# A change to a kernel

A Trainium2 kernel in raw Bass. Each change is traced through the code before it is run; then its result is given, and at the end why.

## The inputs

From the reference program:

~~~python
D_MODEL = 1024
BATCH = 1
SEQ = 1024
DEPTH = 1
CHUNK = 64
Q_BLOCK = 128
SPARSE_Q_BLOCK = 64
D_MIX = D_MODEL
A_HEADS = 4
A_QK_DIM = 64
A_V_DIM = 2 * A_QK_DIM
A_WIDTH = A_HEADS * A_V_DIM
A_QK_WIDTH = A_HEADS * 2 * A_QK_DIM
B_HEADS = 8
B_HEAD_DIM = 64
B_WIDTH = B_HEADS * B_HEAD_DIM
IDX_HEADS = 4
IDX_DIM = 64
TOPK_MAX = 256
N_BUCKETS = 32
MAX_DISTANCE = 128
N_BIAS_HEADS = A_HEADS + B_HEADS
EPS = 1e-6
SPLIT_SIZES = (A_QK_WIDTH, A_QK_WIDTH, A_WIDTH, A_WIDTH,
               B_WIDTH, B_WIDTH, B_WIDTH, B_WIDTH,
               IDX_HEADS * IDX_DIM, IDX_DIM, IDX_HEADS)
D_IN_PROJ = sum(SPLIT_SIZES)
kernel_name = "hybrid_diffattn_dsa_streaming_block"
_drawn_inputs = setup_inputs
def setup_inputs(seed: int = 0) -> dict:
    key = jax.random.key(seed)
    ks = jax.random.split(key, 12)
    f32 = jnp.float32
    x = jax.random.normal(ks[0], (BATCH, SEQ, D_MODEL), f32)
    norm_w = 1.0 + 0.01 * jax.random.normal(ks[1], (DEPTH, D_MODEL), f32)
    w_in = jax.random.normal(ks[2], (DEPTH, D_MODEL, D_IN_PROJ), f32) * D_MODEL ** -0.5
    w_out = jax.random.normal(ks[3], (DEPTH, D_MIX, D_MODEL), f32) * D_MIX ** -0.5
    lambda_q1 = 0.1 * jax.random.normal(ks[4], (DEPTH, A_QK_DIM), f32)
    lambda_k1 = 0.1 * jax.random.normal(ks[5], (DEPTH, A_QK_DIM), f32)
    lambda_q2 = 0.1 * jax.random.normal(ks[6], (DEPTH, A_QK_DIM), f32)
    lambda_k2 = 0.1 * jax.random.normal(ks[7], (DEPTH, A_QK_DIM), f32)
    subln_w = 1.0 + 0.01 * jax.random.normal(ks[8], (DEPTH, A_V_DIM), f32)
    rel_bias = 0.5 * jax.random.normal(ks[9], (N_BUCKETS, N_BIAS_HEADS), f32)
    final_norm_w = 1.0 + 0.01 * jax.random.normal(ks[10], (D_MODEL,), f32)
    return {"x": x, "norm_w": norm_w, "w_in": w_in, "w_out": w_out,
            "lambda_q1": lambda_q1, "lambda_k1": lambda_k1,
            "lambda_q2": lambda_q2, "lambda_k2": lambda_k2,
            "subln_w": subln_w, "rel_bias": rel_bias, "final_norm_w": final_norm_w}
def setup_inputs(seed=0):
    import zlib
    import numpy as np
    out = dict(_drawn_inputs(seed))
    spreads = {}
    factors = {'norm_w': 6.452,
     'lambda_k1': 5.597,
     'lambda_q2': 5.953,
     'subln_w': 8.0,
     'final_norm_w': 5.843}
    for name, (base, spread) in spreads.items():
        noise = np.random.default_rng([zlib.crc32(name.encode()), seed]).standard_normal(out[name].shape)
        drawn = base * np.exp(spread * noise) if base else spread * noise
        out[name] = __import__('jax').numpy.asarray(drawn.astype(out[name].dtype))
    for name, factor in factors.items():
        out[name] = (out[name] * factor).astype(out[name].dtype)
    return out
~~~

## The kernel

This version passes the check below. Parts that the changes do not touch are left out, as marked.

~~~python
import math
import concourse.bass as bass
import numpy as np
from concourse import mybir
SEQ, D_MODEL = 1024, 1024
P = 128
CHUNK = 64
TILES = SEQ // P
DB = D_MODEL // P
WIDTH = 512
HALF = 512
HEAD = 64
BLOCKS = WIDTH // P
# ... lines 14 to 50 left out
def build(nc, x, norm_w, w_in, w_out, lambda_q1, lambda_k1, lambda_q2, lambda_k2, subln_w,
# ... lines 52 to 55 left out
    def place(name, shape, dt, at=None):
        size = int(np.prod(shape[1:])) * (2 if dt == bf16 else 4)
        if at is None:
            at = top[0]
            top[0] += (size + 31) // 32 * 32
        return nc.alloc_sbuf_tensor_at(name, shape, dt, offset=at), at
    big_hi, big_hi_at = place("big_hi", [P, DB, SEQ], f32r)
    big_lo, big_lo_at = place("big_lo", [P, DB, SEQ], f32r)
    qT, qT_at = place("qT", [P, BLOCKS, SEQ], f32)
    kT, kT_at = place("kT", [P, BLOCKS, SEQ], f32)
# ... lines 66 to 73 left out
    score, _ = place("score", [P, max(total, TILES * WIDTH)], f32)
    mixB, _ = place("mixB", [P, BLOCKS, SEQ], f32, at=score_at)
# ... lines 76 to 80 left out
    w_lo, _ = place("w_lo", [P, SW, WIDTH], f32r)
    ident, _ = place("ident", [P, P], f32)
    subln, _ = place("subln", [P, P], f32)
    o_tmp, o_tmp_at = place("o_tmp", [P, 4, P], f32)
    sq_junk, _ = place("sq_junk", [P, P], bf16)
    nw, _ = place("nw", [P, DB], f32)
    probs_x, probs_x_at = place("probs_x", [P, 1, SEQ], f32)
    iw, _ = place("iw", [P, TILES * IDX_HEADS], f32)
    small, _ = place("small", [P, 128], f32)
    top8, _ = place("top8", [P, TILES - SEL0, 8], f32)
# ... lines 91 to 93 left out
    qT_r, _ = place("qT_r", [P, BLOCKS, SEQ], f32r, at=qT_at)
    kT_r, _ = place("kT_r", [P, BLOCKS, SEQ], f32r, at=kT_at)
# ... lines 96 to 103 left out
    q_part, _ = place("q_part", [HEAD, HALF], f32r, at=o_tmp_at)
    biasA_hi, biasA_hi_at = place("biasA_hi", [P, A_HEADS, BAND], f32r)
    near_low, _ = place("near_low", [P, 4, BAND], f32, at=biasA_hi_at)
    near_high, _ = place("near_high", [P, 3, BAND], f32)
    NEAR = 7
    biasA_lo, _ = place("biasA_lo", [P, A_HEADS, BAND], f32r, at=bias_at)
    ident_r, _ = place("ident_r", [P, P], f32r)
    k1_low = [place(f"k1_zero_low{b}", [P, SEQ], f32r)[0] for b in range(2)]
    wf_raw, _ = place("wf_raw", [P, 2, WIDTH], f32, at=probs_at + ROW)
    wf_hi, _ = place("wf_hi", [P, 2, WIDTH], f32r, at=probs_at + 3 * ROW)
# ... lines 114 to 120 stand in the diff
    widx_hi, _ = place("widx_hi", [P, DB, IDX_COLS], f32r, at=mixA_at)
    widx_lo, _ = place("widx_lo", [P, DB, IDX_COLS], f32r, at=bias_at)
    iqT, _ = place("iqT", [P, 2, SEQ], f32, at=v_at)
    ikT, _ = place("ikT", [P, SEQ], f32, at=v_at + 8192)
    iwT, _ = place("iwT", [IDX_HEADS, SEQ], f32, at=mask_at)
    relu, _ = place("relu", [P, RELUS, SEQ], f32, at=probs_at)
    table, _ = place("table", [BUCKETS, A_HEADS + B_HEADS], f32, at=probs_at)
    nw8, _ = place("nw8", [DB, P], f32, at=probs_at + 8192)
    sel, _ = place("sel", [BUCKETS, RELS], f32, at=probs_at + 64)
    band, _ = place("band", [A_HEADS + B_HEADS, RELS], f32, at=v_at + 12288)
    mx_hi, _ = place("mx_hi", [P, 2, DB, P], f32r, at=qT_at)
    mx_lo, _ = place("mx_lo", [P, 2, DB, P], f32r, at=qT_at + 8192)
    xres, _ = place("xres", [P, 2, D_MODEL], f32, at=kT_at)
    fw, _ = place("fw", [P, D_MODEL], f32, at=kT_at + 8192)
    y, _ = place("y", [P, 2, D_MODEL], f32, at=v_at)
    y_out, _ = place("y_out", [P, 2, D_MODEL], f32, at=v_at + 8192)
    y_junk, _ = place("y_junk", [P, D_MODEL], bf16, at=kT_at + 12288)
# ... lines 138 to 145 left out
    rsum = small[:, 28:36]
    rinv = small[:, 36:44]
# ... lines 148 to 157 left out
    ctx = ExitStack()
    with ctx:
        def sem(name):
# ... lines 161 to 166 stand in the diff
        def pair(n):
            return psum[:, n * 2 * HALF:(n + 1) * 2 * HALF]
        x_loaded = [sem(f"x_loaded{t}") for t in range(TILES)]
# ... lines 170 to 219 left out
        exp_done = sem("exp_done")
        combined = sem("combined")
        t_ready = sem("t_ready")
# ... lines 223 to 231 stand in the diff
        kh_copied = [sem(f"kh_copied{r}") for r in range(2)]
        split = sem("split")
        rootA = sem("rootA")
# ... lines 235 to 250 left out
        dve_own = sem("dve_own")
        pool_own = sem("pool_own")
        GROUPS = [(IDX_COL, IDX_COLS, "T")]
# ... lines 254 to 257 left out
        before = [0] + [6 + 8 * g for g in range(9)]
        moved = [0] + [n - 6 for n in before[1:]]
        A_GROUPS, B_GROUPS = range(1, 5), range(5, 9)
        CHUNKS = len(GROUPS) * DB
# ... lines 262 to 266 left out
        STEPS = BLOCKS * TILES
        def place_of(ph, s):
            return s // TILES, ORDER[ph][s % TILES]
        quads = {}
        n = 0
        for ph in range(2):
            for s in range(STEPS):
                nb = place_of(ph, s)[1] + 1
# ... lines 275 to 277 left out
                        quads[ph, s].append((n, m, j, min(4, nb - j)))
                        n += 1
        def probs_of(ph, s, m):
# ... lines 281 to 287 stand in the diff
            need = 1 if place_of(u // (2 * STEPS), u // 2 % STEPS)[1] < HALF // P else 2
            first = min(range(S_BANKS[u // (2 * STEPS)] - need + 1), key=lambda k: (max(last[k:k + need]), k))
            score_bank[u], bank_free[u] = first, max(last[first:first + need])
# ... lines 291 to 296 left out
        for q in range(n):
            mover[q] = 1 if q in short else 0
            moves[q] = sum(mover[k] == mover[q] for k in range(q + 1))
        def wait_moved(q):
            nc.tensor.wait_ge(t_moved[mover[q]], moves[q])
        def bank_user(n):
            return max(u for u in range(4 * STEPS)
                       if score_bank[u] <= n < score_bank[u] + (1 if place_of(1, u // 2 % STEPS)[1] < HALF // P else 2))
# ... lines 305 to 310 left out
        def h_bank(n):
            return bank(n if n < DB else 3 + n % DB % 3)
        def idx_cols(half, c):
            return slice(HALF // 2 if half == 0 and c < 2 else half * HALF, (half + 1) * HALF)
        def column_block(t):
            return divmod(t, 2)
        def wait_chunk_used(eng, n):
            g, d = divmod(n, DB)
            if d == DB - 1:
                eng.wait_ge(bank_ready, before[g + 1])
            elif g == Q_GROUP and d % 2 == 1:
# ... lines 322 to 330 left out
        def w_staged(n):
# ... lines 332 to 334 left out
            return w_raw[:, r, :] if n < CHUNKS or r == 0 else w_tail[:, r - 1, :]
# ... lines 336 to 339 left out
        def wait_loaded(eng, n):
            if n in FILLS:
                eng.wait_ge(wf_loaded[n % 2], 16 * ((n - Q0) // 2 + 1))
            else:
                eng.wait_ge(w_loaded[n % SW], 16 * sum(k % SW == n % SW and k not in FILLS for k in range(n + 1)))
# ... lines 345 to 348 left out
        near_units = [2 * s + m for s in range(STEPS) for m in range(2) if place_of(1, s)[1] >= SEL0]
        near_of = {u: k for k, u in enumerate(near_units)}
# ... lines 351 to 355 left out
        def last_step(t):
            return (BLOCKS - 1) * TILES + ORDER[1].index(t)
# ... lines 358 to 362 left out
            return 2 * t + len(pieces(t)) - 1
        def y_bank(t, p, width):
            return bank(4 + 2 * (t % 2) + p)[:, 0:width] if p < 2 else bank(0)[:, 0:width]
# ... lines 366 to 371 stand in the diff
        def _(sp):
            def load_x(t):
                sp.dma_start(xs[:, t, :], x[0, t * P:(t + 1) * P, :]).then_inc(x_loaded[t], 16)
            def load_chunk(n):
                if n in (Q0 + 2, Q0 + 3):
                    wait_split(sp, n - 1)
                elif n == Q0 + 5:
                    wait_split(sp, Q0 + 3)
                elif n >= SW and n not in FILLS:
                    wait_split(sp, same_slot(n))
                if n // DB == Q_GROUP:
                    c, h = divmod(n - Q0, 2)
                    c0 = GROUPS[Q_GROUP][0] + c * P
                    src = w_in[0, h * HALF:(h + 1) * HALF, c0:c0 + P].rearrange("(d p) c -> p d c", p=P)
                    into = wf_loaded[n % 2] if n in FILLS else w_loaded[n % SW]
                    sp.dma_start(w_staged(n).rearrange("p (d c) -> p d c", c=P), src).then_inc(into, 16)
                    return
                if n < CHUNKS:
                    c0, cols, _ = GROUPS[n // DB]
                    d = n % DB
                    src = w_in[0, d * P:(d + 1) * P, c0:c0 + cols]
                else:
                    d, half = divmod(n - CHUNKS, 2)
                    cols = WIDTH
                    src = w_out[0, d * P:(d + 1) * P, half * WIDTH:(half + 1) * WIDTH]
                sp.dma_start(w_staged(n)[:, 0:cols], src).then_inc(w_loaded[n % SW], 16)
            for t in range(TILES):
                load_x(t)
                if t == TILES // 2 - 1:
                    for n in range(SW):
                        load_chunk(n)
            for n in range(SW, DB):
                load_chunk(n)
            sp.dma_start(table[:, :], rel_bias).then_inc(table_loaded, 16)
            sp.dma_start(sel[:, :], selector).then_inc(table_loaded, 16)
            sp.dma_start(subln[:, :], subln_w.to_broadcast([P, P])).then_inc(consts_loaded, 16)
            for k, row in enumerate((lambda_q1, lambda_k1, lambda_q2, lambda_k2)):
                sp.dma_start(lam4[:, k, :], row.to_broadcast([P, HEAD])).then_inc(consts_loaded, 16)
            for n in range(DB, DB + SW):
                load_chunk(n)
            nh = A_HEADS + B_HEADS
            sp.wait_ge(band_out, 1)
            sp.dma_start(bass.AP(compact, 0, [[RELS, nh], [1, RELS]]), band[:, :]).then_inc(band_stored, 16)
            sp.wait_ge(band_stored, 16)
            sp.dma_start(bass.AP(scratch, 0, [[nh * RELS, P], [1, nh * RELS]]),
                         bass.AP(compact, 0, [[0, P], [1, nh * RELS]])).then_inc(band_stored, 16)
            sp.wait_ge(band_stored, 32)
            def load_bias(h):
                sp.dma_start(bias[:, h, :],
                             bass.AP(scratch, h * RELS + P - 1, [[nh * RELS - 1, P], [1, BAND]])
                             ).then_inc(bias_loaded, 16)
            def copy_keys(ph, b):
                _, k0, k1 = stacks[ph][b % 2]
                sp.wait_ge(kh_made, ph * BLOCKS + b + 1)
                sp.dma_start(k0[HEAD:P, :].bitcast(f32), k0[0:HEAD, :].bitcast(f32)).then_inc(kh_copied[b % 2], 16)
                sp.dma_start(k1[0:HEAD, :].bitcast(f32), k1[HEAD:P, :].bitcast(f32)).then_inc(kh_copied[b % 2], 16)
            sp.wait_ge(bank_ready, before[1])
            for h in range(A_HEADS):
                load_bias(h)
            for n in range(DB + SW, Q0 - 2):
                load_chunk(n)
            load_chunk(Q0)
            load_chunk(Q0 + 1)
            load_chunk(Q0 - 2)
            load_chunk(Q0 - 1)
            copy_keys(0, 0)
            copy_keys(0, 1)
            load_chunk(Q0 + 2)
            copy_keys(0, 2)
            load_chunk(Q0 + 3)
            copy_keys(0, 3)
            sp.wait_ge(s_ready, units_before(0, BLOCKS - 1))
            for n in range(Q0 + 4, Q0 + 4 + SW):
                load_chunk(n)
            for h in range(A_HEADS, nh):
                load_bias(h)
            for n in range(Q0 + 4 + SW, CHUNKS):
                load_chunk(n)
            copy_keys(1, 0)
            load_chunk(CHUNKS)
# ... lines 452 to 462 stand in the diff
                         ).then_inc(fw_loaded, 16)
            for t in range(TILES + 1):
                if t < TILES:
                    if t >= 2:
                        sp.wait_ge(y_summed, 2 * t - 2)
                    sp.dma_start(xres[:, t % 2, :], x[0, t * P:(t + 1) * P, :]
                                 ).then_inc(xres_loaded[t % 2], 16)
                if t >= 1:
                    sp.wait_ge(y_scaled[1], t)
                    sp.dma_start(out[0, (t - 1) * P:t * P, CUT:D_MODEL], y_out[:, (t - 1) % 2, CUT:D_MODEL]
                                 ).then_inc(stored[(t - 1) % 2], 16)
            sp.wait_ge(stored[0], 16 * TILES)
            sp.wait_ge(stored[1], 16 * TILES)
        @block.gpsimd
        def _(pool):
# ... lines 478 to 482 left out
            link(pool.memset(ident[:, :], 0.0))
            pool.affine_select(out=ident[:, :], in_=ident[:, :], compare_op=ALU.not_equal, fill=1.0,
                               base=0, pattern=[[-1, P]], channel_multiplier=1).then_inc(consts_made, 1)
            for tile in k1_low:
                pool.memset(tile[0:HEAD, :].bitcast(f32), 0.0)
            pool.wait_ge(x_rstd, 3)
            pool.tensor_scalar(xs[:, 2, :], xs[:, 2, :], rstd[:, 2:3], 0.0, ALU.mult, ALU.add
# ... lines 490 to 496 left out
            def rounded(out, src):
                return pool.tensor_scalar(out, src, 1.0, 0.0, ALU.mult, ALU.add)
            def rest(out, src, high):
                return pool.tensor_tensor(out, src, high.bitcast(f32), ALU.subtract)
            def split_q(ph, b, half):
                c = slice(half * HALF, (half + 1) * HALF)
                q1, k0, _ = stacks[ph][b % 2]
                part = q_part[:, :] if b == 0 else k0[0:HEAD, c]
                link(rounded(q1[HEAD:P, c], qT[HEAD:P, b, c]))
                link(rest(q1[0:HEAD, c], qT[HEAD:P, b, c], q1[HEAD:P, c]))
                link(rounded(part, qT[0:HEAD, b, c]))
                link(rest(qT_r[HEAD:P, b, c], qT[0:HEAD, b, c], part))
                ins = rounded(qT_r[0:HEAD, b, c], qT[0:HEAD, b, c])
                if half == 1:
                    ins.then_inc(split, 1)
                    pool.wait_ge(split, ph * BLOCKS + b + 1)
                else:
                    link(ins)
            def split_k(ph, b, half):
                c = slice(half * HALF, (half + 1) * HALF)
                _, k0, k1 = stacks[ph][b % 2]
                link(rounded(k0[0:HEAD, c], kT[0:HEAD, b, c]))
                link(rounded(k1[HEAD:P, c], kT[HEAD:P, b, c]))
                link(rest(k1_low[b % 2][HEAD:P, c], kT[HEAD:P, b, c], k1[HEAD:P, c]))
                link(rest(kT_r[0:HEAD, b, c], kT[0:HEAD, b, c], k0[0:HEAD, c]))
                ins = pool.memset(kT_r[HEAD:P, b, c].bitcast(f32), 0.0)
                if half == 1:
                    ins.then_inc(kh_made, 1)
                    pool.wait_ge(kh_made, ph * BLOCKS + b + 1)
# ... lines 526 to 564 left out
            for s in range(STEPS):
# ... lines 566 to 569 left out
                pool.wait_ge(o_moved, s + 1)
                pool.tensor_tensor(g, g, o_tmp[:, s % 4, :], ALU.mult).then_inc(o_gated, 1)
# ... lines 572 to 580 left out
                elif s == 14:
                    low(Q0 + 3)
                elif s == STEPS - 4:
                    low(Q0 + 4)
            pool.wait_ge(consts_loaded, 16 * 5)
            link(pool.tensor_scalar(subln[:, :], subln[:, :], 1.0 - LAMBDA_INIT, 0.0, ALU.mult, ALU.add))
            for n in range(Q0 + 5, B_GROUPS[-1] * DB):
                low(n)
                if n // DB in B_GROUPS[1:3] and n % 4 == 2:
# ... lines 590 to 594 left out
                    for s in steps:
                        b, i = place_of(0, s)
                        g = mixA[:, i, b * P:(b + 1) * P]
                        ins = pool.tensor_scalar(g, g, rA[:, s:s + 1], 0.0, ALU.mult, ALU.add)
                    link(ins)
                    for s in steps:
                        b, i = place_of(0, s)
                        g = mixA[:, i, b * P:(b + 1) * P]
                        pool.tensor_tensor(g, g, subln[:, :], ALU.mult).then_inc(mixA_done, 1)
            project_low(1)
            def w_out_parts(n):
                d, half = divmod(n - CHUNKS, 2)
                dst = slice(half * WIDTH, (half + 1) * WIDTH)
                wait_loaded(pool, n)
                pool.tensor_scalar(big_hi[:, d, dst], w_staged(n), 1.0, 0.0, ALU.mult, ALU.add
                                   ).then_inc(wout_hi, 1)
                pool.wait_ge(wout_hi, n - CHUNKS + 1)
                pool.tensor_tensor(big_lo[:, d, dst], w_staged(n),
                                   big_hi[:, d, dst].bitcast(f32), ALU.subtract).then_inc(w_lo_made, 1)
            def near(k):
                s, m = divmod(near_units[k], 2)
                b, i = place_of(1, s)
# ... lines 617 to 630 left out
            for s in range(STEPS):
                b, piece = divmod(s, TILES)
                near_through(NEAR + sum(u < 2 * s for u in near_units))
                if b < 3 and piece < 4:
                    pool.wait_ge(near_made, ahead[0])
                    split_part(1, b + 1, piece)
                elif (b, piece) in OUT_TIMES:
                    n = CHUNKS + OUT_TIMES.index((b, piece))
                    w_out_parts(n)
                    wait_split(pool, n)
            pool.wait_ge(s_ready, 4 * STEPS)
# ... lines 642 to 648 stand in the diff
                pool.tensor_tensor(lo, src, hi.bitcast(f32), ALU.subtract).then_inc(mixBT_split, 1)
            mixB_parts(0)
            for n in range(LATE, CHUNKS + 2 * DB):
# ... lines 652 to 655 left out
        def _(act):
# ... lines 657 to 666 left out
            def high_h(n):
                half, d = divmod(n, DB)
# ... lines 669 to 688 left out
            act.activation(nw[:, :], bank(7)[:, 0:DB], ACT.Copy).then_inc(nw_moved, 1)
# ... lines 690 to 711 left out
            def move(g):
                kind = GROUPS[g][2]
# ... lines 714 to 770 left out
            def move_ik(twin):
                act.wait_ge(bank_ready, 1)
                act.activation(ikT[twin * HEAD:(twin + 1) * HEAD, 0:HALF],
                               bank(IDX_BANKS[0][0])[0:HEAD, :], ACT.Copy).then_inc(idx_moved, 1)
# ... lines 775 to 801 left out
            def exp(ph, s, m):
# ... lines 803 to 813 left out
                act.activation(probs_of(ph, s, m)[:, 0:length], score_of(u, 0, length), ACT.Exp,
                               bias=negmax[:, u % 4:u % 4 + 1], scale=-1.0,
                               accum_out=rsum[:, u % 8:u % 8 + 1]).then_inc(exp_done, 1)
# ... lines 817 to 824 left out
            def finish(s):
                if s >= 1:
                    act.wait_ge(o_squared, s)
                act.wait_ge(o_moved, s + 1)
# ... lines 829 to 832 left out
            for s in range(STEPS + 2):
                qs = quads[0, s - 1] if 1 <= s <= STEPS else []
# ... lines 835 to 864 left out
            for s in range(STEPS + 1):
                qs = quads[1, s - 1] if s >= 1 else []
# ... lines 867 to 901 left out
        def _(pe):
# ... lines 903 to 917 left out
            pe.transpose(bank(7)[:, 0:DB], nw8[:, :], ident[0:DB, 0:DB]).then_inc(nw_turned, 1)
# ... lines 919 to 1039 left out
            def project(g):
                c0, cols, kind = GROUPS[g]
                for d in range(DB):
# ... lines 1043 to 1045 left out
                    for t in range(8):
                        if d == 0 and g == A_GROUPS[0]:
                            pe.wait_ge(idx_relu, (TILES - SEL0) * IDX_HEADS - 3 + t // 2)
                        elif d == 0 and g == B_GROUPS[1]:
                            if t < FILL_BANK:
                                pe.wait_ge(bank_moved, moved[g - 1] + 4 + t + 1)
                            elif t == O_BANK:
                                pe.wait_ge(o_moved, STEPS)
# ... lines 1054 to 1106 left out
            def scores(ph, s, m):
# ... lines 1108 to 1113 left out
                if bank_free[u] >= 0:
                    pe.wait_ge(exp_done, bank_free[u] + 1)
                if s % TILES == 0 and m == 0:
                    pe.wait_ge(kh_made, ph * BLOCKS + b + 1)
                    pe.wait_ge(kh_copied[b % 2], 32 * (ph * BLOCKS // 2 + b // 2 + 1))
                    pe.wait_ge(split, ph * BLOCKS + b + 1)
# ... lines 1120 to 1137 left out
            def turn(ph, s, quad):
                q, m, j, nj = quad
                if ph == 0:
                    pe.wait_ge(combined, s + 1)
                else:
                    pe.wait_ge(exp_done, (STEPS + s) * 2 + m + 1)
                if q >= 2:
                    wait_moved(q - 2)
                p = probs_of(ph, s, m)
                for k in range(nj):
                    ins = pe.transpose(bank(T_BANK + q % 2)[:, k * P:(k + 1) * P],
                                       p[:, (j + k) * P:(j + k + 1) * P], ident[:, :])
                ins.then_inc(t_ready, 1)
            def weigh(s, quad):
                q, m, j, nj = quad
                b, i = place_of(0, s)
                if j == 0 and s >= 1:
                    pe.wait_ge(o_moved, s)
                wait_moved(q)
                for k in range(nj):
                    ins = pe.matmul(bank(O_BANK)[:, 0:P], probsT[0][:, q % 4, k * P:(k + 1) * P],
                                    v[:, j + k, b * P:(b + 1) * P], start=(j + k == 0), stop=(j + k == i))
                ins.then_inc(pv_done, 1)
            def weigh_heads(s, first, second):
                b, i = place_of(1, s)
                j, nj = first[2:]
                if j == 0:
                    pe.wait_ge(o_moved, STEPS + s)
                wait_moved(first[0])
                wait_moved(second[0])
                for k in range(nj):
                    for q, m, _, _ in (first, second):
                        cols = slice(b * P + m * HEAD, b * P + (m + 1) * HEAD)
                        ins = pe.matmul(bank(O_BANK)[m * HEAD:(m + 1) * HEAD, 0:P], v[:, j + k, cols],
                                        probsT[1][:, q % 4, k * P:(k + 1) * P],
# ... lines 1173 to 1183 stand in the diff
                else:
                    pe.wait_ge(mixT_lo, t - 1)
                for c in range(4):
                    ins = pe.transpose(bank(2 * t % 4)[:, c * P:(c + 1) * P], mixA[:, t, c * P:(c + 1) * P],
                                       ident[:, :])
                ins.then_inc(mixT_ready, 1)
            def attend_all():
                scores(0, 0, 0)
                scores(0, 0, 1)
                for s in range(STEPS + 1):
                    t = s - 1
                    qs = quads[0, t] if t >= 0 else []
# ... lines 1196 to 1199 left out
                    if s == STEPS:
                        pe.wait_ge(exp_done, 2 * STEPS)
                        rest_of_query(Q0 + 4, 0)
                    for quad in qs[0:2]:
                        turn(0, t, quad)
# ... lines 1205 to 1210 left out
                    for quad in qs:
                        weigh(t, quad)
            FIRST_TURNS = 10
            def attend_chosen():
                scores(1, 0, 0)
                scores(1, 0, 1)
# ... lines 1217 to 1224 stand in the diff
                    if s == 0:
# ... lines 1226 to 1241 stand in the diff
                    elif s == STEPS:
                        turn_mix(1)
                    for k in range(0, len(qs), 2):
                        weigh_heads(t, qs[k], qs[k + 1])
# ... lines 1246 to 1250 left out
            for t in range(TILES):
                if 2 <= t + 1 < TILES:
                    turn_mix(t + 1)
# ... lines 1254 to 1260 stand in the diff
                        pe.wait_ge(y_summed, 2 * (t - 2) + half + 1)
                    cols = slice(c0, c1)
                    o = y_bank(t, half, c1 - c0)
                    for e in range(DB):
                        if t == 0:
                            wait_split(pe, CHUNKS + 2 * e + half)
                        if e == BLOCKS and half == 0:
                            pe.wait_ge(mixBT_split, t + 1)
                        for k, (a, w) in enumerate(((mx_hi, big_hi), (mx_hi, big_lo), (mx_lo, big_hi))):
# ... lines 1270 to 1273 left out
        def _(dve):
            own = [0]
            def link(ins):
                own[0] += 1
                ins.then_inc(dve_own, 1)
                dve.wait_ge(dve_own, own[0])
            def inverse_root(root, var, done, a):
                link(dve.reciprocal(root, root))
                link(dve.scalar_tensor_tensor(out=a, in0=root, scalar=-0.5, in1=root, op0=ALU.mult, op1=ALU.mult))
                link(dve.tensor_tensor(a, a, var, ALU.mult))
                ins = dve.scalar_tensor_tensor(out=root, in0=a, scalar=1.5, in1=root, op0=ALU.add, op1=ALU.mult)
# ... lines 1285 to 1289 left out
            def low_h(n):
                half, d = divmod(n, DB)
                cols = slice(half * HALF, (half + 1) * HALF)
                dve.wait_ge(hT_hi, n + 1)
                dve.scalar_tensor_tensor(out=big_lo[:, d, cols], in0=h_bank(n), scalar=nw[:, d:d + 1],
                                         in1=big_hi[:, d, cols].bitcast(f32), op0=ALU.mult,
# ... lines 1296 to 1298 left out
            def refine(root, half_var, done):
                link(dve.reciprocal(root, root))
                link(dve.scalar_tensor_tensor(out=t_a[:, 0:1], in0=root, scalar=half_var, in1=root, op0=ALU.mult,
                                              op1=ALU.mult))
                dve.scalar_tensor_tensor(out=root, in0=t_a[:, 0:1], scalar=1.5, in1=root, op0=ALU.add, op1=ALU.mult
                                         ).then_inc(done, 1)
            def norm_one(t):
                dve.wait_ge(x_squared, t + 1)
                dve.tensor_scalar(varx[:, t:t + 1], ssx[:, t:t + 1], -0.5 / D_MODEL, -0.5 * EPS, ALU.mult, ALU.add
# ... lines 1308 to 1312 left out
            def variance(t):
                dve.wait_ge(x_squared, t + 2)
                dve.tensor_scalar(varx[:, t:t + 2], ssx[:, t:t + 2], 1.0 / D_MODEL, EPS, ALU.mult, ALU.add
# ... lines 1316 to 1321 left out
            def scale_x(t, cols=slice(0, D_MODEL)):
                dve.tensor_scalar(xs[:, t, cols], xs[:, t, cols], rstd[:, t:t + 1], None, ALU.mult
# ... lines 1324 to 1346 left out
            def move_iwT(half):
# ... lines 1348 to 1350 left out
                dve.tensor_scalar(iwT[:, cols], o, IDX_SCALE, None, ALU.mult).then_inc(iwT_moved, 1)
# ... lines 1352 to 1398 left out
            dve.tensor_copy(band[:, :], bank(2)[0:nh, P:P + RELS]).then_inc(band_out, 1)
# ... lines 1400 to 1406 left out
            for twin in range(2):
                dve.tensor_copy(ikT[twin * HEAD:(twin + 1) * HEAD, HALF:SEQ],
                                bank(IDX_BANKS[1][0])[0:HEAD, :]).then_inc(ik_moved, 1)
            for n in range(6, EARLY):
                add_idx(n)
            move_iw(range(TILES // 2, TILES), bank(5), 2)
# ... lines 1413 to 1415 left out
            for m in range(2):
                link(dve.tensor_tensor(lam4[:, 2 * m, :], lam4[:, 2 * m, :], lam4[:, 2 * m + 1, :], ALU.mult))
# ... lines 1418 to 1426 left out
            def later(ins):
                own[0] += 1
                ins.then_inc(dve_own, 1)
                return own[0]
            far_done, inverted, factor_done = {}, {}, {}
            def far_min(ph, s, m):
                i = place_of(ph, s)[1]
# ... lines 1434 to 1439 left out
                elif far:
                    least = farmin[:, u % 4:u % 4 + 1]
                    o = score_of(u, 0, far)
                    far_done[u] = later(dve.tensor_tensor_reduce(
                        out=o, in0=o, in1=mask[:, score_off[i]:score_off[i] + far], scale=1.0,
                        scalar=UNSEEN_MIN, op0=ALU.add, op1=ALU.min, accum_out=least))
            def soften(ph, s, m):
                b, i = place_of(ph, s)
# ... lines 1448 to 1452 left out
                if u in far_done:
                    dve.wait_ge(dve_own, far_done[u])
                    least = farmin[:, u % 4:u % 4 + 1]
                o = score_of(u, length - w, length)
                if u >= 4:
                    dve.wait_ge(exp_done, u - 3)
# ... lines 1459 to 1463 left out
                dve.tensor_tensor_reduce(out=o, in0=o, in1=added, scale=1.0,
                                         scalar=least, op0=ALU.add, op1=ALU.min,
                                         accum_out=negmax[:, u % 4:u % 4 + 1]).then_inc(max_ready, 1)
# ... lines 1467 to 1473 stand in the diff
                        dve.wait_ge(t_ready, q + 1)
                        if q >= 4:
                            dve.wait_ge(pv_done, q - 3)
                        dve.tensor_copy(probsT[ph][:, q % 4, 0:nj * P], bank(T_BANK + q % 2)[:, 0:nj * P]
                                        ).then_inc(t_moved[1], 1)
            def factor(s):
                c = 2 * s % 8
                dve.wait_ge(dve_own, inverted[0, s])
                factor_done[s] = later(dve.scalar_tensor_tensor(
                    out=comb_c[:, s % 2:s % 2 + 1], in0=rsum[:, c:c + 1], scalar=neglam,
                    in1=rinv[:, c + 1:c + 2], op0=ALU.mult, op1=ALU.mult))
            def combine(s):
                dve.wait_ge(dve_own, factor_done[s])
                length = P * (place_of(0, s)[1] + 1)
                p1, p2 = (probs_of(0, s, m)[:, 0:length] for m in range(2))
                dve.scalar_tensor_tensor(out=p1, in0=p2, scalar=comb_c[:, s % 2:s % 2 + 1], in1=p1,
                                         op0=ALU.mult, op1=ALU.add).then_inc(combined, 1)
            def finishA(s):
# ... lines 1492 to 1495 left out
                dve.tensor_scalar(o_tmp[:, s % 4, :], bank(O_BANK)[:, 0:P],
                                  rinv[:, 2 * s % 8:2 * s % 8 + 1], None, ALU.mult).then_inc(o_moved, 1)
# ... lines 1498 to 1505 left out
            for s in range(STEPS):
# ... lines 1507 to 1510 left out
                invert(0, s)
# ... lines 1512 to 1519 left out
            link(dve.tensor_scalar(ssA, ssA, 1.0 / P, EPS, ALU.mult, ALU.add))
# ... lines 1521 to 1528 left out
            select(1, SEL0 + 1, TILES - 2, done=range(SEL0 + 1, TILES - 2))
            select(1, TILES - 1)
# ... lines 1531 to 1554 stand in the diff
                                  bank(2 * t % 4)[:, :].rearrange("p (c q) -> p c q", q=P),
                                  mx_hi[:, t % 2, 0:BLOCKS, :].bitcast(f32), ALU.subtract
                                  ).then_inc(mixT_lo, 1)
# ... lines 1558 to 1560 left out
            soften(1, 0, 0)
            far_min(1, 0, 1)
            soften(1, 0, 1)
# ... lines 1564 to 1583 stand in the diff
                if t >= 1:
                    k = t - 1
                    dve.wait_ge(xres_loaded[k % 2], 16 * (k // 2 + 1))
# ... lines 1587 to 1591 left out
                    for p, (c0, c1) in enumerate(pieces(k)):
# ... lines 1593 to 1601 left out
                        dve.tensor_tensor(y_out[:, k % 2, c0:c1], y[:, k % 2, c0:c1], fw[:, c0:c1], ALU.mult
                                          ).then_inc(y_weighed, 1)
                        dve.wait_ge(y_squared, q + 1)
                        if p == 0:
                            link(dve.tensor_scalar(halfvar0, ssA[:, q:q + 1], -0.5 / D_MODEL, -0.5 * EPS, ALU.mult,
                                                   ALU.add))
                            dve.tensor_scalar(t_a[:, 1:2], ssA[:, q:q + 1], 1.0 / D_MODEL, EPS, ALU.mult, ALU.add
                                              ).then_inc(y_var, 1)
                        elif q < n:
                            link(dve.scalar_tensor_tensor(out=halfvar0, in0=ssA[:, q:q + 1], scalar=-0.5 / D_MODEL,
                                                          in1=halfvar0, op0=ALU.mult, op1=ALU.add))
                            dve.wait_ge(y_var, q - k)
                            dve.scalar_tensor_tensor(out=t_a[:, 1:2], in0=ssA[:, q:q + 1], scalar=1.0 / D_MODEL,
                                                     in1=t_a[:, 1:2], op0=ALU.mult, op1=ALU.add
                                                     ).then_inc(y_var, 1)
                    link(dve.scalar_tensor_tensor(out=halfvar, in0=ssA[:, n:n + 1], scalar=-0.5 / D_MODEL,
                                                  in1=halfvar0, op0=ALU.mult, op1=ALU.add))
# ... lines 1619 to 1623 left out
                    dve.tensor_scalar(rest_of_row, rest_of_row, rstd[:, k:k + 1], None, ALU.mult
# ... lines 1625 to 1627 left out
def kernel(**inputs):
# ... lines 1629 to 1636 left out
    for name, a in arrays.items():
        args.append(nc.dram_tensor(name, a.shape, f32, kind="ExternalInput").ap())
    args.append(nc.dram_tensor("out_y", (1, SEQ, D_MODEL), f32, kind="ExternalOutput").ap())
# ... lines 1640 to 1642 left out
~~~

## The check

Each version is built for the chip and then run in the instruction-level simulator with its race detector on. The run must end, and the outputs must be finite and agree with the reference within bounds. A version can fail by a data race, a semaphore race, a deadlock, NaN or inf, wrong values, a read of memory that it has not written, or a refusal by the build. The simulator fills memory that was never written with NaN and refuses most reads of bytes that still belong to an earlier tile.

## Change 1, to the kernel above

~~~diff
--- before.py
+++ after.py
@@ -114,7 +114,7 @@
     wf_lo, _ = place("wf_lo", [P, 2, WIDTH], f32r, at=probs_x_at)
     assert top[0] <= nc.sbuf_usable_end, (top[0], nc.sbuf_usable_end)
     w_tail, _ = place("w_tail", [P, 2, WIDTH], f32, at=w_hi_at + 2 * ROW)
-    shares, _ = place("shares", [P, 2, HEAD], f32, at=o_tmp_at)
+    shares, _ = place("shares", [P, 4, P], f32, at=o_tmp_at)
     lam4, _ = place("lam4", [P, 4, HEAD], f32, at=mask_at + 4096)
     xs, _ = place("xs", [P, TILES, D_MODEL], f32, at=qT_at)
     x_junk, _ = place("x_junk", [P, D_MODEL], bf16, at=probs_at + 12 * 1024)
@@ -161,6 +161,7 @@
             return ctx.enter_context(nc.semaphore(name))
         psum = ctx.enter_context(nc.psum_tensor("psum", [P, 8 * HALF], f32))
         scratch = nc.dram_tensor("bias_scratch", [P * (A_HEADS + B_HEADS) * RELS], f32, kind="Internal")
+        sum_rows = nc.dram_tensor("sum_rows", [4 * 2 * P], f32, kind="Internal")
         compact = nc.dram_tensor("bias_row", [(A_HEADS + B_HEADS) * RELS], f32, kind="Internal")
         def bank(n):
             return psum[:, n * HALF:(n + 1) * HALF]
@@ -223,9 +224,10 @@
         t_moved = [sem("t_moved_act"), sem("t_moved_dve")]
         pv_done = sem("pv_done")
         o_moved = sem("o_moved")
-        shares_made = sem("shares_made")
-        shares_turned = sem("shares_turned")
-        gate_scaled = sem("gate_scaled")
+        sums_inverted = sem("sums_inverted")
+        shares_stored = sem("shares_stored")
+        shares_loaded = sem("shares_loaded")
+        mixB_scaled = sem("mixB_scaled")
         o_squared = sem("o_squared")
         o_gated = sem("o_gated")
         kh_made = sem("kh_made")
@@ -281,7 +283,7 @@
             if ph == 1:
                 return probs[:, (2 * s + m) % 4, :]
             return probs[:, s % 2 if m == 0 else 2, :]
-        S_BANKS, BACK_BANK, O_BANK, T_BANK = (4, 4), 4, 5, 6
+        S_BANKS, O_BANK, T_BANK = (4, 5), 5, 6
         score_bank, bank_free = {}, {}
         last = [-1] * S_BANKS[1]
         for u in range(4 * STEPS):
@@ -366,6 +368,7 @@
         REST_AHEAD = 2
         OUT_TIMES = [(0, 4), (1, 4), (1, 6), (2, 4), (2, 6)] + [(3, piece) for piece in range(7)]
         LATE = CHUNKS + len(OUT_TIMES)
+        SHARE_LAG = 4
         WARM_TURNS, BETWEEN = 36, (4, 5)
         block = ctx.enter_context(nc.Block())
         @block.sync
@@ -452,11 +455,35 @@
             wait_chunk_used(sp, CHUNKS - 1)
             load_chunk(CHUNKS + 1)
             load_chunk(CHUNKS + 2)
-            for b in range(1, BLOCKS):
-                copy_keys(1, b)
-                for n in range(CHUNKS + 3 + (0, 1, 3)[b - 1], CHUNKS + 3 + (1, 3, 6)[b - 1]):
-                    load_chunk(n)
-            for n in range(CHUNKS + 9, CHUNKS + 2 * DB):
+            def store_sums(s):
+                c = 2 * s % 8
+                sp.wait_ge(sums_inverted, s + 1)
+                if s >= 4:
+                    sp.wait_ge(shares_loaded, 32 * (s - 3))
+                sp.dma_start(bass.AP(sum_rows, s % 4 * 2 * P, [[1, P], [P, 2]]), rinv[:, c:c + 2],
+                             allow_slow_non_contiguous=True
+                             ).then_inc(shares_stored, 16)
+            def load_shares(s):
+                sp.wait_ge(shares_stored, 16 * (s + 1))
+                if s >= 4:
+                    sp.wait_ge(mixB_scaled, s - 3)
+                for m in range(2):
+                    sp.dma_start(shares[m * HEAD:(m + 1) * HEAD, s % 4, :],
+                                 bass.AP(sum_rows, (s % 4 * 2 + m) * P, [[0, HEAD], [1, P]])
+                                 ).then_inc(shares_loaded, 16)
+            for s in range(STEPS):
+                b, piece = divmod(s, TILES)
+                store_sums(s)
+                if s >= 1:
+                    load_shares(s - 1)
+                if piece == 5 and b + 1 < BLOCKS:
+                    copy_keys(1, b + 1)
+                for k, (after, split_at) in enumerate(OUT_TIMES):
+                    if s == after * TILES + split_at + 2:
+                        load_chunk(CHUNKS + 3 + k)
+            load_shares(STEPS - 1)
+            for n in range(CHUNKS + 3 + sum(b * TILES + piece + 2 < STEPS for b, piece in OUT_TIMES),
+                           CHUNKS + 2 * DB):
                 load_chunk(n)
             sp.wait_ge(s_ready, 4 * STEPS)
             sp.dma_start(fw[:, :], final_norm_w.rearrange("(o n) -> o n", o=1).to_broadcast([P, D_MODEL])
@@ -642,7 +669,7 @@
             def mixB_parts(t):
                 hi, lo = mx_hi[:, t % 2, BLOCKS:DB, :], mx_lo[:, t % 2, BLOCKS:DB, :]
                 src = mixB[:, :, t * P:(t + 1) * P]
-                pool.wait_ge(o_moved, STEPS + last_step(t) + 1)
+                pool.wait_ge(mixB_scaled, last_step(t) + 1)
                 if t >= 2:
                     pool.wait_ge(y_ready, 2 * t - 2)
                 link(pool.tensor_scalar(hi, src, 1.0, 0.0, ALU.mult, ALU.add))
@@ -1173,11 +1200,6 @@
                                         start=(j + k == 0), stop=(j + k == i))
                         if k == nj - 1:
                             ins.then_inc(pv_done, 1)
-            def turn_shares(s):
-                pe.wait_ge(shares_made, s + 1)
-                pe.wait_ge(gate_scaled, s)
-                pe.transpose(bank(BACK_BANK)[:, 0:P], shares.rearrange("p m d -> p (m d)"), ident[:, :]
-                             ).then_inc(shares_turned, 1)
             def turn_mix(t):
                 if t < 2:
                     pe.wait_ge(exp_done, bank_user(2 * t % 4) + 1)
@@ -1217,8 +1239,7 @@
                 for s in range(STEPS + 1):
                     t = s - 1
                     qs = quads[1, t] if t >= 0 else []
-                    long = len(qs) == 4
-                    for quad in qs[0:1 if long else 2]:
+                    for quad in qs[0:2]:
                         turn(1, t, quad)
                     if s + 1 < STEPS:
                         scores(1, s + 1, 0)
@@ -1226,16 +1247,10 @@
                         pe.wait_ge(bank_moved, moved[B_GROUPS[-1] + 1])
                         for _ in range(FIRST_TURNS):
                             pe.transpose(bank(T_BANK + 1)[:, 0:P], ident[:, :], ident[:, :])
-                    if long:
-                        turn(1, t, qs[1])
-                    elif qs:
-                        turn_shares(t)
                     if s + 1 < STEPS:
                         scores(1, s + 1, 1)
-                    if long:
-                        turn(1, t, qs[2])
-                        turn_shares(t)
-                        turn(1, t, qs[3])
+                    for quad in qs[2:4]:
+                        turn(1, t, quad)
                     if s == STEPS - 1:
                         pe.wait_ge(mixA_done, STEPS)
                         turn_mix(0)
@@ -1254,7 +1269,7 @@
                 pe.wait_ge(mixT_lo, t + 1)
                 for half, (c0, c1) in enumerate(pieces(t)):
                     if t == 0 and half == 0:
-                        pe.wait_ge(gate_scaled, STEPS)
+                        pe.wait_ge(exp_done, bank_user(4) + 1)
                     elif t == 0:
                         pe.wait_ge(o_moved, 2 * STEPS)
                     if t >= 2 and half < 2:
@@ -1467,7 +1482,12 @@
             def invert(ph, s):
                 c = 2 * s % 8
                 dve.wait_ge(exp_done, 2 * (ph * STEPS + s) + 2)
-                inverted[ph, s] = later(dve.reciprocal(rinv[:, c:c + 2], rsum[:, c:c + 2]))
+                if ph == 0:
+                    inverted[ph, s] = later(dve.reciprocal(rinv[:, c:c + 2], rsum[:, c:c + 2]))
+                    return
+                if s >= 4:
+                    dve.wait_ge(shares_stored, 16 * (s - 3))
+                dve.reciprocal(rinv[:, c:c + 2], rsum[:, c:c + 2]).then_inc(sums_inverted, 1)
             def turned(ph, quads):
                 for q, m, j, nj in quads:
                     if mover[q] == 1:
@@ -1531,24 +1551,17 @@
             last_score = score[:, score_off[TILES - 1]:score_off[TILES - 1] + SEQ]
             dve.tensor_scalar(mask[:, score_off[TILES - 1]:score_off[TILES - 1] + SEQ], last_score, TAKEN, MASKED,
                               ALU.not_equal, ALU.mult).then_inc(last_mask_made, 1)
-            def share(s):
-                c = 2 * s % 8
-                dve.wait_ge(dve_own, inverted[1, s])
-                if s >= 1:
-                    dve.wait_ge(shares_turned, s)
-                dve.tensor_copy(shares[:, :, :], rinv[:, c:c + 2].unsqueeze(2).broadcast_to([P, 2, HEAD])
-                                ).then_inc(shares_made, 1)
-            def scale_gate(s):
-                b, i = place_of(1, s)
-                g = mixB[:, b, i * P:(i + 1) * P]
-                dve.wait_ge(shares_turned, s + 1)
-                dve.tensor_tensor(g, bank(BACK_BANK)[:, 0:P], g, ALU.mult).then_inc(gate_scaled, 1)
             def finishB(s):
                 b, i = place_of(1, s)
                 g = mixB[:, b, i * P:(i + 1) * P]
-                dve.wait_ge(gate_scaled, s + 1)
                 dve.wait_ge(pv_done, quads_through(1, s))
                 dve.tensor_tensor(g, bank(O_BANK)[:, 0:P], g, ALU.mult).then_inc(o_moved, 1)
+            def scale_mix(s):
+                b, i = place_of(1, s)
+                g = mixB[:, b, i * P:(i + 1) * P]
+                dve.wait_ge(o_moved, STEPS + s + 1)
+                dve.wait_ge(shares_loaded, 32 * (s + 1))
+                dve.tensor_tensor(g, g, shares[:, s % 4, :], ALU.mult).then_inc(mixB_scaled, 1)
             def mix_low(t):
                 dve.wait_ge(mixT_hi, t + 1)
                 dve.tensor_tensor(mx_lo[:, t % 2, 0:BLOCKS, :],
@@ -1564,20 +1577,26 @@
             dve.wait_ge(bank_moved, moved[9])
             for s in range(STEPS + 2):
                 qs = quads[1, s - 1] if 1 <= s <= STEPS else []
-                if 1 <= s <= STEPS:
-                    invert(1, s - 1)
-                    share(s - 1)
+                few = len(qs) == 2
+                if s >= SHARE_LAG and not few:
+                    scale_mix(s - SHARE_LAG)
                 if s >= 2:
                     finishB(s - 2)
                 turned(1, qs)
+                if qs and not few:
+                    invert(1, s - 1)
                 if s + 1 < STEPS:
                     for m in range(2):
                         far_min(1, s + 1, m)
                         soften(1, s + 1, m)
-                if 1 <= s <= STEPS:
-                    scale_gate(s - 1)
+                if few:
+                    invert(1, s - 1)
+                    if s >= SHARE_LAG:
+                        scale_mix(s - SHARE_LAG)
                 if STEPS - 1 <= s <= STEPS:
                     mix_low(s - STEPS + 1)
+            for s in range(STEPS + 2 - SHARE_LAG, STEPS):
+                scale_mix(s)
             for t in range(TILES + 1):
                 if 2 <= t < TILES:
                     mix_low(t)
~~~

### Trace

1. The diff in order.
- `shares` grows from `[P, 2, HEAD]` to `[P, 4, P]` at `o_tmp_at`.
- A DRAM tensor `sum_rows` of 4*2*P floats is added.
- Semaphores `shares_made`, `shares_turned`, `gate_scaled` go; `sums_inverted`, `shares_stored`, `shares_loaded`, `mixB_scaled` come.
- `S_BANKS` goes from (4, 4) to (4, 5); `BACK_BANK` 4 goes. `SHARE_LAG = 4` is added.
- SP gains `store_sums`, `load_shares` and a step loop that also places `copy_keys` and the late chunks.
- Pool: `mixB_parts` waits `mixB_scaled`.
- PE: `turn_shares` is removed, turns are regrouped, and the first output bank waits `bank_user(4)`.
- DVE: `invert(1, s)` signals `sums_inverted`; `share` and `scale_gate` go; `finishB` loses a wait; `scale_mix` is added.

2. Space of `shares`. It takes 4*128*4 = 2048 bytes, the same as `o_tmp` `[P, 4, P]` at the same offset, so nothing beyond `o_tmp` is touched. `q_part` (512 floats, 2048 bytes) also lies there and `split_q(1, 0, half)` writes it. Can a share load land while Pool uses it? The first load follows `sums_inverted` 1, hence `exp_done` of phase 1, hence `scores(1, 0, m)`, which waits `split` >= 5, raised by the last operation of that split. Pool's phase-0 reads of `o_tmp` come earlier on its queue, and `link` waits lie between. This closes.

3. Layout. `store_sums` sends partition p, column m to `sum_rows[(s % 4)*256 + m*128 + p]`. `load_shares` gives rows 64m to 64m+63 of slot s%4 the 128 values of head m. `finishB` holds heads on partitions and queries on the free axis, so `g * shares[:, s % 4, :]` multiplies each query by its inverse sum. The values agree with the old transpose. SBUF partitions come from dim 0 in both DMAs, and `scale_mix` uses three SBUF operands starting at partition 0. Legal.

4. DVE trips. At s = 4 `scale_mix(0)` runs; `finishB(0)` ran at s = 2. At s = 33 (`STEPS + 1`) `qs` is empty, `few` is False, and `scale_mix(29)` runs; the tail loop does 30 and 31. All 32 steps are covered once, in order, so `mixB_scaled` counts match `last_step(t) + 1`. `finishB` to `scale_mix` on the same bytes is guarded by `o_moved` >= STEPS + s + 1.

5. Can the loop hang? `scale_mix(s - 4)` needs load s-4, issued after store s-3, which needs `invert(1, s - 3)` from DVE trip s-2. `invert(1, s - 1)` needs store s-5. `copy_keys(1, b + 1)` comes at piece 5, before step 8(b+1), and Pool's four split pieces are pieces 0 to 3. Late chunks: of 12 `OUT_TIMES`, (3, 6) gives 3*8+6+2 = 32, outside the loop; 11 are loaded, and the remainder begins at CHUNKS+14. No chunk is doubled or lost. No cycle appears.

6. PSUM. Phase 1 scores now may use bank 4. The final use waits `exp_done` through `bank_user(4)`, and bank 5 waits `o_moved`. At the start, `last[4]` is -1 since phase 0 uses banks 0 to 3, so a one-bank unit would pick bank 4 with `bank_free` -1 and no printed `exp_done` wait. Was bank 4 evacuated from the last projection? The wait `moved[B_GROUPS[-1] + 1]` at s == 0 follows `scores(1, 0, 0)`, `scores(1, 0, 1)` and `scores(1, 1, 0)`. The lines inside `scores` that might wait per bank, and `ORDER`, are left out, so this stays open as a possible fault.

7. `shares_stored`. Each `store_sums(s)` adds 16 on one semaphore. SP's order is store 0; store 1, then wait >= 16, load 0; store 2, then wait >= 32, load 1. Is store 0 complete before store 1 is issued? Between them SP only waits `sums_inverted` >= 2. DVE's `invert(1, 1)` has no store wait, since `s >= 4` is false. So stores 0 and 1 are both in flight when `wait_ge(shares_stored, 16)` stands. The Trainium skill's DMA page says that the engines of a DMA finish independently, each with its own +1, that a mix from two transfers in flight can fill a count, and that one semaphore per in-flight slot is needed. The wait of 16 can be met by increments of store 1 with store 0 incomplete.

8. Does a middle trip restore order? At s = 10, SP waited 16*9 in trip 9, so stores 0 to 8 are complete; store 9 may still be flying. `store_sums(10)` waits `sums_inverted` >= 11 and `shares_loaded` >= 32*7, which do not reach store 9. Then `load_shares(9)` waits 160 while stores 9 and 10 both add. The same holds at s = 31. Being on one queue does not order completion, by the same page. Not closed.

9. `shares_loaded`. `load_shares(s)` adds 32 by two DMAs. `load_shares(s + 1)` waits `shares_stored` and, from 4, `mixB_scaled` >= s - 2; neither covers load s. So loads s and s+1 can be in flight together, up to four with the lag, while DVE waits `32 * (s + 1)` for one of them. The increments of load 1 can satisfy the wait for load 0. The same fault in a second semaphore, with stale `shares` as a consequence.

10. Comparison with the other semaphores: `kh_copied` has two members, `xres_loaded` and `stored` two, `w_loaded` one per slot, `x_loaded` one per tile; `band_stored` waits 16 before its second DMA. `consts_loaded` is waited for at the full 16*5 where printed. The new two alone take a partial count with several DMAs outstanding.

11. Weighing. Placement, layout, counts and progress close. The overlap on `shares_stored` arises at the first wait, 16 with stores 0 and 1 unordered, and repeats on `shares_loaded`. The bank 4 entry is only possible. A detector of waits that different increments can meet is expected to report the `shares_stored` wait, unless it treats same-queue DMAs as completing in order.

Verdict before the run: it fails with a semaphore race (chance of passing: 25 in 100).

### Result

The version failed with a semaphore race.

~~~text
SemaphoreRace: SP (I-324) waits for semaphore $173 shares_stored >= 16, which can be met by SP (I-320) (incremented it to 16) and also by SP (I-322) (incremented it to 32): on hardware the wait may pass after either.
~~~

## Trying a fix

Step 7 found this: the wait `shares_stored` >= 16 is `load_shares(0)`'s, and I-320 and I-322 are stores 0 and 1, both in flight. Step 9's `shares_loaded` has the same slip. Each needs one semaphore per slot, `s % 4`, with waits counted per slot.

~~~diff
--- before.py
+++ after.py
@@ -226,6 +226,6 @@
         o_moved = sem("o_moved")
         sums_inverted = sem("sums_inverted")
-        shares_stored = sem("shares_stored")
-        shares_loaded = sem("shares_loaded")
+        shares_stored = [sem(f"shares_stored{r}") for r in range(4)]
+        shares_loaded = [sem(f"shares_loaded{r}") for r in range(4)]
         mixB_scaled = sem("mixB_scaled")
         o_squared = sem("o_squared")
@@ -460,10 +460,10 @@
                 sp.wait_ge(sums_inverted, s + 1)
                 if s >= 4:
-                    sp.wait_ge(shares_loaded, 32 * (s - 3))
+                    sp.wait_ge(shares_loaded[s % 4], 32 * (s // 4))
                 sp.dma_start(bass.AP(sum_rows, s % 4 * 2 * P, [[1, P], [P, 2]]), rinv[:, c:c + 2],
                              allow_slow_non_contiguous=True
-                             ).then_inc(shares_stored, 16)
+                             ).then_inc(shares_stored[s % 4], 16)
             def load_shares(s):
-                sp.wait_ge(shares_stored, 16 * (s + 1))
+                sp.wait_ge(shares_stored[s % 4], 16 * (s // 4 + 1))
                 if s >= 4:
                     sp.wait_ge(mixB_scaled, s - 3)
@@ -471,5 +471,5 @@
                     sp.dma_start(shares[m * HEAD:(m + 1) * HEAD, s % 4, :],
                                  bass.AP(sum_rows, (s % 4 * 2 + m) * P, [[0, HEAD], [1, P]])
-                                 ).then_inc(shares_loaded, 16)
+                                 ).then_inc(shares_loaded[s % 4], 16)
             for s in range(STEPS):
                 b, piece = divmod(s, TILES)
@@ -1487,5 +1487,5 @@
                     return
                 if s >= 4:
-                    dve.wait_ge(shares_stored, 16 * (s - 3))
+                    dve.wait_ge(shares_stored[s % 4], 16 * (s // 4))
                 dve.reciprocal(rinv[:, c:c + 2], rsum[:, c:c + 2]).then_inc(sums_inverted, 1)
             def turned(ph, quads):
@@ -1561,5 +1561,5 @@
                 g = mixB[:, b, i * P:(i + 1) * P]
                 dve.wait_ge(o_moved, STEPS + s + 1)
-                dve.wait_ge(shares_loaded, 32 * (s + 1))
+                dve.wait_ge(shares_loaded[s % 4], 32 * (s // 4 + 1))
                 dve.tensor_tensor(g, g, shares[:, s % 4, :], ALU.mult).then_inc(mixB_scaled, 1)
             def mix_low(t):
~~~

A slot's next store follows `sums_inverted`, which DVE raises after its own store wait, and SP's wait precedes it too. A slot's next load follows `mixB_scaled` and SP's wait for the old load. So no uncounted increment can fill a wait. Six more semaphores are needed. The first use of bank 4 in phase 1, which rests on left-out lines of `scores`, may be a hidden second fault. Chance of passing: 70 in 100.

The patched version passed the check.

The run confirms that per-slot semaphores remove the race; the patched version was not run on a chip. The patch cures the fault: it adds no order between slots, and gives up only six more semaphores and none of the change. No run tested the `shares_loaded` hunk alone. The forecast's doubt about bank 4 did not show in this check, and the forecast said that it rests on left-out lines.

## Why change 1 failed

The deciding rule is in the Trainium skill's DMA page: a DMA's engines finish independently, so two transfers in flight on one semaphore can fill a count between them. Before the change no DMA was involved: DVE and PE passed the shares through `shares_made` and `shares_turned`, one increment per instruction.

A chip could be harmed too: by that page the wait may pass with store 0 unfinished, and load 0 could then read stale `sum_rows` (not run).

The trace in hindsight. The verdict was right, and step 7 decided it.

Step 8 is false in "so stores 0 to 8 are complete". In trip 9 the wait of 144 stands with store 9 already issued, so up to 160 can have been added and 144 proves no particular set of stores; step 7's own argument applies. Step 9's "up to four" is no bound for the same reason: it takes partial waits on these two semaphores as proof that the earlier transfers are complete.

Step 10's "The new two alone" rests on left-out lines, since several waits, such as those on `bias_loaded`, are not printed. Step 6 left bank 4 open because part of `scores` is unseen; the patched version keeps those lines and passes, so the doubt is settled for this check only. The slip that step 9 found on `shares_loaded` is gone from the patched version, though no run reported it by itself. Step 11's doubt is settled: one queue earned no completion order.

To carry over. When a change puts several DMAs on one semaphore, check for each wait whether a DMA that it does not count is ordered neither after the wait nor after the increments that the wait counts; being on one issuing queue does not order their completions. DMAs that one wait counts together in full, such as the two halves of a share load, may share a semaphore.
